# A change to a kernel

A Trainium2 kernel in raw Bass. Each change is traced through the code before it is run; then its result is given, and at the end why.

## The inputs

From the reference program:

~~~python
D_MODEL = 1024
BATCH = 1
SEQ = 1024
DEPTH = 2
DEC_BATCH = 8
DEC_SEQ = 4
PAST_LEN = 256
PAGE_SIZE = 128
N_A_LAYERS = DEPTH // 2
N_B_LAYERS = DEPTH - N_A_LAYERS
D_RNN = D_MODEL
N_RG_BLOCKS = 8
RG_BLOCK = D_RNN // N_RG_BLOCKS
RG_CONV_W = 4
RG_C = 8.0
HEAD_DIM = 64
N_HEADS = D_MODEL // (2 * HEAD_DIM)
D_K = N_HEADS * 2 * HEAD_DIM
D_V = N_HEADS * 2 * HEAD_DIM
ATTN_SCALE = HEAD_DIM ** -0.5
D_FF = 3 * D_MODEL
FFN_CONV_W = 3
N_BUCKETS = 32
MAX_DISTANCE = 128
Q_BLOCK = 128
EPS = 1e-6
NEG_INF = -1e30
kernel_name = 'yoco_rglru_diffattn_step'
~~~

The reference program's inputs, by name, type and shape:

~~~text
x_prompt: float32 [1, 1024, 1024]
x_sample: float32 [8, 4, 1024]
state_rglru_h: float32 [1, 8, 1024]
state_rglru_conv: float32 [1, 8, 3, 1024]
state_ffn_conv: float32 [2, 8, 2, 6144]
cache_k: float32 [20, 128, 8, 2, 64]
cache_v: float32 [20, 128, 8, 128]
page_table: int32 [8, 2]
rel_bias: float32 [32, 8]
norm_mix: float32 [2, 1024]
norm_ffn: float32 [2, 1024]
final_norm: float32 [1024]
rg_w_in: float32 [1, 1024, 2048]
rg_conv_w: float32 [1, 4, 1024]
rg_conv_b: float32 [1, 1024]
rg_w_a: float32 [1, 8, 128, 128]
rg_b_a: float32 [1, 1024]
rg_w_x: float32 [1, 8, 128, 128]
rg_b_x: float32 [1, 1024]
rg_lambda: float32 [1, 1024]
rg_w_out: float32 [1, 1024, 1024]
kv_norm: float32 [1024]
w_kv: float32 [1024, 2048]
attn_w_q: float32 [1, 1024, 1024]
lam_q1: float32 [1, 64]
lam_k1: float32 [1, 64]
lam_q2: float32 [1, 64]
lam_k2: float32 [1, 64]
attn_subln: float32 [1, 128]
attn_w_o: float32 [1, 1024, 1024]
ffn_w_up: float32 [2, 1024, 6144]
ffn_conv_w: float32 [2, 3, 6144]
ffn_conv_b: float32 [2, 6144]
ffn_w_down: float32 [2, 3072, 1024]
~~~

## The kernel

This version passes the check below. Parts that the changes do not touch are left out, as marked.

~~~python
from contextlib import ExitStack
import numpy as np
import concourse.bass as bass
from concourse import mybir
P = 128
D = 1024
KT = D // P
SEQ = 1024
NB, NS = 8, 4
TS = NB * NS
T = SEQ + TS
NCH = 3
CH = T // NCH
# ... lines 14 to 18 left out
HD = 64
DFF = 3072
FT = DFF // P
GROUPS = FT // 2
RW = 4
FW = 3
# ... lines 25 to 168 left out
C_RGB = C_RGW + RW * KT
# ... lines 170 to 179 left out
QUARTERS = 4
# ... lines 181 to 236 left out
BANK, TURN = places()
FINAL = 5 * KT
FLO = (0, 400, 800)
FW_ = (400, 400, 256)
def final_cols(c):
    return slice(FLO[c], FLO[c] + FW_[c])
def root_cols(c):
    return slice(FLO[c] // QUARTERS, (FLO[c] + FW_[c]) // QUARTERS)
# ... lines 245 to 248 left out
def program(nc, I, O, S):
# ... lines 250 to 252 left out
    with ExitStack() as ctx:
        top = [(nc.sbuf_base + 63) // 64 * 64]
        def at(name, shape, dt, offset):
            assert offset + 4 * int(np.prod(shape[1:])) <= nc.sbuf_usable_end, name
            return nc.alloc_sbuf_tensor_at(name, shape, dt, offset=offset)
# ... lines 258 to 274 left out
        COL = sb("columns", [P, NCOL])
        ONES = sb("ones", [P, P])
        IDENT = sb("ident", [P, P])
        PICK = sb("first_rows", [P, P])
        EPSC = sb("eps", [P, 1])
        CARRY = sb("carriers", [P, 15])
        HBA = sb("half_b_a", [P, KT])
        HBX = sb("half_b_x", [P, KT])
        SP2 = sb("softplus_twice", [P, KT])
        SPM = sb("softplus_minus_4", [P, KT])
        SPT = sb("softplus_tmp", [P, 4, KT])
        NLAM = sb("neg_lambda", [P, 4])
        SUBG = sb("subln_scaled", [P, 1])
# ... lines 288 to 295 left out
        RINV = sb("inverse_rms", [P, T])
        l0 = top[0]
        LINEW = 1088
        Z = [sb(f"line{i}", [P, LINEW]) for i in range(7)]
        sb("behind_lines", [P, 192])
        c0 = top[0]
        XC1 = sb("xc1", [P, LINEW])
# ... lines 303 to 320 left out
        CONVT = at("conv_tmp", [P, LINEW], F32,
                   n0 - 4 * LINEW)
# ... lines 323 to 326 left out
        def region(lo, hi):
            o = [lo]
            def place(name, shape, dt=F32):
                t = at(name, shape, dt, o[0])
                o[0] += (4 * int(np.prod(shape[1:])) + 31) // 32 * 32
# ... lines 332 to 337 stand in the diff
        W2LO = [wr(f"last_w_lo{s}", [P, KT, P], F32R) for s in range(2)]
        er = region(l0 + 7 * 4 * LINEW, f0)
        tiles_at = [region(h1, n0)] * 6 + [region(l0, l0 + 2 * 4 * LINEW)] * 6 + [er] * 12
        SHI, SLO = {}, {}
        for n, (j, s, low) in enumerate((j, s, low) for s in (1, 2, 3) for j in range(4) for low in range(2)):
            (SLO if low else SHI)[s, j] = tiles_at[n](f"s{s}_{'lo' if low else 'hi'}{j}", [P, CH], F32R)
# ... lines 344 to 349 left out
        zr, cr, fr = region(l0, c0), region(c0, c1), region(g0, end)
        RT = at("roots_by_third", [P, CH], F32, l0 + 5 * 4 * LINEW)
        RQ = at("roots_by_quarter", [P, QT + TS], F32, l0 + 3 * 4 * LINEW)
        QHI, QLO, KHI, KLO = ([] for _ in range(4))
        for p, place in enumerate((xr, yr)):
            for name, hi, lo in (("q", QHI, QLO), ("k", KHI, KLO)):
                hi.append(place(f"{name}_high{p}", [P, SEQ], F32R))
                lo.append(place(f"{name}_low{p}", [P, SEQ], F32R))
        KC = xr("k_pages", [P, NB * NPG, PAGE])
        VC = xr("v_pages", [P, NB * NPG, P])
        KS = xr("k_sample", [P, TS])
# ... lines 361 to 373 left out
        SMK = cr("sample_mask", [P, TS + 2])
        OQ = fr("o_q", [P, 2, 8, P])
        OSM = fr("o_sample", [P, NH, TS])
        OSQ = fr("o_sample_sq", [P, NH, TS])
        SW = fr("sample_w_t", [P, NPG, TS])
        SWN = fr("sample_w_new_t", [P, TS])
        SOUT = fr("sample_out", [P, SBB, P])
        SC1 = fr("sample_c1", [P, NPG, TS])
        SCN = fr("sample_c1_new", [TS, TS])
# ... lines 383 to 387 left out
        PS = ctx.enter_context(nc.psum_tensor("psum", [P, 8, 512], F32))
# ... lines 389 to 396 left out
        sq_done, sum_done, sum_mm, root_done = (
            sem(n) for n in ("sq_done", "sum_done", "sum_mm", "root_done"))
# ... lines 399 to 405 left out
        line_mm, line_read, row_out, line_out = (
            sem(n) for n in ("line_mm", "line_read", "row_out", "line_out"))
# ... lines 408 to 411 left out
        FULL = dict(u_state=2 * FT, u_used=2 * FT, tap_done=2 * FT, vc_ready=FT, gc_ready=FT, gg_ready=FT, hf_ready=FT,
                    hh_ready=FT, hl_ready=FT, tail_out=16, op_hi=len(OP), op_lo=LOWS["op_lo"], dve_lo=LOWS["dve_lo"], mm=len(STEP),
# ... lines 414 to 421 left out
            def at(self, name, n):
                return FSEMS[name], n + self.l * FULL[name]
# ... lines 424 to 443 left out
        pick_set, quarter_ready, spread_mm, spread_read = (
            sem(n) for n in ("pick_set", "quarter_ready", "spread_mm", "spread_read"))
        third_ready, third_mm, third_read = (
            sem(n) for n in ("third_ready", "third_mm", "third_read"))
# ... lines 448 to 460 left out
        def as_acc(line):
            return line.rearrange("p (c t) -> p c t", c=NCH)
# ... lines 463 to 517 left out
                wait_half(eng, l, op)
        def first_third(line):
            return line[:, FW - 1:FW - 1 + CH]
        def h_hi(f):
# ... lines 522 to 527 stand in the diff
            eng.wait_ge(ev_done, EV[e] + 1)
        def wait_event_read(eng, *e):
            eng.wait_ge(ev_free[BANK[e]], TURN[e] + 1)
        def wait_weights_read(eng, g):
# ... lines 532 to 550 left out
        def _(sp):
# ... lines 552 to 554 left out
            def pairs(lo, hi):
                for u in range(lo, hi):
# ... lines 557 to 612 left out
            def sample_bias(h):
                for r in range(NS):
                    off = REL0 - PAST - r
                    sp.dma_start(SBI[r:P:NS, TS:SCOLS + NS],
# ... lines 617 to 671 left out
            for c, lo in ((c, lo) for c in range(NCH) for lo in range(0, KT, 2)):
# ... lines 673 to 675 left out
                sp.dma_start(O["y"][:, lo:hi, cols], X[:, lo:hi, cols]).then_inc(y_out, 16)
            sp.wait_ge(y_out, 16 * NCH * KT // 2)
# ... lines 678 to 682 left out
        def _(pool):
            pool.memset(ONES[:, :], 1.0).then_inc(pool_const, 1)
            pool.memset(EPSC[:, :], EPS).then_inc(pool_const, 1)
# ... lines 686 to 742 left out
            def split_scaled(n):
                u = U_A + n
                s = u % 2
                if n < 2:
                    pool.wait_ge(*FS[0].at("mm", max(SLOTS_END[2 * n:2 * n + 2])))
# ... lines 748 to 762 left out
            def low_qk(n):
                h, k = divmod(n, 3)
                hi, lo = ((QHI, QLO), (KHI, KLO))[k]
                pool.wait_ge(qkh_done, 2 * h + k + 1)
                pool.tensor_tensor(lo[h % 2][:, :], RAW[n % 2][:, 0:SEQ], hi[h % 2][:, :].bitcast(F32),
# ... lines 768 to 786 left out
        def _(pe):
            def product(s, k, a, hi, lo, start, stop, whi=WHI, wlo=WLO):
                for c in range(NCH):
                    for w, r, first, final in ((whi, hi, True, False), (wlo, hi, False, False),
                                               (whi, lo, False, True)):
# ... lines 792 to 795 left out
            def unit(u, a, lows=None, release=False):
                pe.wait_ge(w_lo, whole(u))
                wait_room(pe, a)
                if lows is None and not release:
                    s = u % 2
                    for c in range(NCH):
                        cols = slice(c * CH, (c + 1) * CH)
# ... lines 803 to 809 left out
                for k in range(KT):
                    if lows is not None:
                        pe.wait_ge(nlo_done, lows + k + 1)
                    last = product(u % 2, k, a, XNH[:, k, :], XNL[:, k, :], k == 0, k == KT - 1)
                    if release and k < KT - 1:
# ... lines 815 to 830 stand in the diff
                pe.wait_ge(dve_const, 1)
                for c in range(2):
                    last = pe.matmul(PS[0:NH, 6 + c, :], TAB[:, :], HOT[:, c * 512:(c + 1) * 512],
                                     start=True, stop=True)
# ... lines 835 to 844 left out
            def first(j, ks):
                for k in ks:
                    for w, r in ((WHI, XNH), (WLO, XNH), (WHI, XNL)):
# ... lines 848 to 854 left out
                        for c in range(NCH):
# ... lines 856 to 867 left out
            norm_sum(0)
# ... lines 869 to 898 left out
            def ffn(l, norm, a_end):
                q = FS[l]
                def block(z, op, k, hi, lo, start):
# ... lines 902 to 904 left out
                    return pe.matmul(out, op_hi(op)[:, k, :], lo, start=False, stop=True, skip_group_check=True)
                def ready(op):
                    wait_low(pe, l, op)
                def straight(f, val):
                    if f:
                        pe.wait_ge(*q.at("k_read", 2 * f - 1 + val))
                    for k in range(KT):
# ... lines 912 to 915 left out
                        if k % 4 == 3:
                            last.then_inc(q["mm"], 1)
                def part(z, op, hi, lo, start):
                    ready(op)
                    for k in range(4):
                        last = block(z, op, k, hi[k], lo[k], start and k == 0)
                    last.then_inc(q["mm"], 1)
# ... lines 923 to 929 left out
                        pe.wait_ge(*q.at("s_lo", S_AT[3, s]))
                def pair(f):
                    a = up_banks(f)
# ... lines 933 to 939 stand in the diff
                            pe.wait_ge(*q.at("a_read", 2))
                        else:
                            pe.wait_ge(*q.at("x_read", outs_before(f)))
# ... lines 943 to 976 left out
                def first_pair():
                    wait_read(pe, a_end - 2)
                    def tiles(val, half, thirds):
                        op = (("b12", "b22") if val else ("b11", "b21"))[half], 0
                        ready(op)
                        for k in range(4 * half, 4 * half + 4):
                            if not val:
                                pe.wait_ge(*q.at("xl", k + 1))
                            for c in thirds:
                                cols = slice(c * CH, (c + 1) * CH)
                                last = block((2, 5, 7)[c] if val else (0, 1, 6)[c], op, k % 4, XNH[:, k, cols],
                                             XNL[:, k, cols], k == 0)
                        return last
# ... lines 990 to 999 stand in the diff
                        pe.wait_ge(*q.at(what, n))
                def down(g, outs, pair_before):
                    for o in outs:
# ... lines 1003 to 1017 left out
                        for c in range(NCH):
# ... lines 1019 to 1025 left out
                        last.then_inc(q["mm"], 1)
# ... lines 1027 to 1042 left out
            for k in range(KT):
                last = product((U_A + 1) % 2, k, A_A + 1, XNH[:, k, :], XNL[:, k, :], k == 0,
                               k == KT - 1)
                if k == 6:
                    pe.wait_ge(root_done, 4)
                    pe.wait_ge(sum_done, (KT - 1) * 3)
                    for c in range(NCH):
                        sums = pe.matmul(PS[32 * c:32 * (c + 1), 6, 0:CH], ONES[:, 0:32],
                                         Z[2][:, c * CH:(c + 1) * CH], start=True, stop=True)
                    sums.then_inc(sum_mm, 1)
# ... lines 1053 to 1059 stand in the diff
                    last = pe.matmul(PS[:, (6, 7, 2)[c], 0:CH], PICK[rows, :], RT[rows, :],
                                     start=True, stop=True)
                last.then_inc(third_mm, 1)
            pos = [0]
            def fill(n):
                for j in range(pos[0], min(pos[0] + n, PRODUCTS)):
                    q, k = divmod(j, KT)
                    m, c = divmod(q, NCH)
# ... lines 1068 to 1075 left out
                    s, cols = (U_A + m) % 2, slice(c * CH, (c + 1) * CH)
# ... lines 1077 to 1089 left out
            def scores(g):
# ... lines 1091 to 1101 left out
                for b in range(0, n, 512):
                    w = min(512, n - b)
                    for j, (q, k) in enumerate(((QHI, KHI), (QLO, KHI), (QHI, KLO))):
                        for c in range(2):
                            rows = slice(c * HD, (c + 1) * HD)
                            last = pe.matmul(PS[:, 2 + 2 * c + b // 512, 0:w],
                                             q[p][rows, i * P:(i + 1) * P], k[p][rows, b:b + w],
# ... lines 1109 to 1139 left out
            def sample_scores(h):
# ... lines 1141 to 1144 left out
                for bb in range(SBB):
                    for j in range(SG):
                        b = SG * bb + j
                        pe.matmul(PS[32 * j:32 * (j + 1), z, 0:TS], QP[:, 32 * b:32 * (b + 1)], KS[:, :],
                                  start=(bb == 0), stop=(bb == SBB - 1))
                for bb in range(SBB):
                    for j in range(SG):
                        b = SG * bb + j
                        last = pe.matmul(PS[32 * j:32 * (j + 1), z, TS:SCOLS],
# ... lines 1154 to 1157 left out
            def sample_weights(h):
                z = open_event("weights", h)
                pe.transpose(PS[0:TS, z, 3 * P:4 * P], RAW[(3 * h + 2) % 2][:, SEQ:T], IDENT[:, :])
                pe.wait_ge(spn_done, h + 1)
                pe.transpose(PS[0:TS, z, 0:P], SPR[:, 0:TS], IDENT[:, :])
                for g in range(NPG):
                    last = pe.transpose(PS[:, z, (g + 1) * P:(g + 2) * P],
                                        SPR[:, TS + g * P:TS + (g + 1) * P], IDENT[:, :])
# ... lines 1166 to 1191 left out
            def project(k, j, chunks):
# ... lines 1193 to 1195 left out
                for c in chunks:
                    cols = slice(c * CH, (c + 1) * CH)
# ... lines 1198 to 1203 left out
                                     start=False, stop=(k == KT - 1))
                if k == KT - 1:
                    last.then_inc(acc_done, 1)
# ... lines 1207 to 1213 stand in the diff
                if g >= 2:
                    turn_weights(g - 2)
                if g >= 3:
# ... lines 1217 to 1236 left out
            pe.matmul(PS[:, z, 0:NH * TS], ONES[:, :], OSQ[:, :, :].rearrange("p h t -> p (h t)"),
# ... lines 1238 to 1253 left out
            project(6, 0, range(NCH))
# ... lines 1255 to 1258 left out
            project(7, 0, range(NCH))
            for k in range(6, NH):
                project(k, 1, range(NCH))
# ... lines 1262 to 1292 left out
            def final_sums(c, z, line, first, end):
                n = FW_[c] // QUARTERS
                for j in range(QUARTERS):
                    lo = FLO[c] + n * j
                    last = pe.matmul(PS[32 * j:32 * (j + 1), z, 0:n], ONES[:, 0:32],
                                     line[:, lo:lo + n], start=first, stop=end)
                if end:
                    last.then_inc(fin_mm, 1)
            def final_spread(c, z):
                pe.wait_ge(fin_inv, c + 1)
                pe.wait_ge(picks_set, 1 + QUARTERS)
                n = FW_[c] // QUARTERS
                for j in range(QUARTERS):
# ... lines 1306 to 1308 left out
            pe.wait_ge(root_done, 8)
# ... lines 1310 to 1330 left out
        def _(act):
            step = Steps(act, act_step)
            def square(r, k):
                if k >= 2:
                    act.wait_ge(sum_done, (KT - 1) * r + max(1, k - 2))
                act.activation(squares(r, k), X[:, k, :], ACT.Square).then_inc(sq_done, 1)
            def high(gain, k):
# ... lines 1338 to 1344 stand in the diff
                act.activation(RINV[:, SEQ:T], PS[:, y, lo:lo + TS], ACT.Sqrt, bias=EPSC[:, :],
                               scale=1.0 / D).then_inc(root_done, 1)
            def norm_after_units(l, r, a0, gain, released):
                q = FS[l]
                def base(j):
                    act.activation(STMP[j][:, 0], X[:, j, CH:2 * CH], ACT.Copy, scale=col(gain + j)
                                   ).then_inc(q["s_base"], 1)
                def s_high(j, s):
                    act.wait_ge(*q.at("s_sum", 4 * j + s))
                    out = SHI[s, j] if s == 4 else SHI[s, j][:, :]
                    act.activation(out, STMP[j][:, s % 4], ACT.Copy).then_inc(q["s_hi"], 1)
                def row_high(k):
                    act.activation(XNH[:, k, :], X[:, k, :], ACT.Copy, scale=col(gain + k)).then_inc(q["xh"], 1)
# ... lines 1358 to 1376 left out
                row_high(KT - 1)
                act.activation(CARRY[:, 11 + 2 * l:12 + 2 * l], EPSC[:, :], ACT.Sqrt)
                for op in (("b12", 0), ("b22", 0)):
# ... lines 1380 to 1394 stand in the diff
                act.activation(op_hi(op) if out is None else out, op_src(op), ACT.Copy).then_inc(FS[l]["op_hi"], 1)
            def top(l, op):
                if l and op[:2] == ("d", GROUPS - 1):
                    act.wait_ge(*FS[l].at("mm", STEP["p4", FT - 1] + 1))
                    wait_src(act, l, op)
                    weights_top(l, op, last_hi(op[2]))
                else:
                    act.wait_ge(*FS[l].at("mm", SLOT[op][1]))
                    wait_src(act, l, op)
                    weights_top(l, op)
            def copied(l, f, step):
                act.wait_ge(*FS[l].at("mm", STEP[step, f] + 1))
                z = up_banks(f) + (step == "p5")
                to = {"p1": Z[2][:, 0:CH], "p5": Z[4][:, FW - 1 + CH:FW - 1 + 2 * CH], "p6": Z[4][:, FW - 1:FW - 1 + CH]}
                act.activation(to[step], PS[:, z, 0:CH], ACT.Copy).then_inc(FS[l]["copied"], 1)
            act.wait_ge(pool_const, 4)
            act.activation(CARRY[:, 10:11], EPSC[:, :], ACT.Copy)
            def raw(n):
                act.wait_ge(sum_done, KT - 1)
                wait_acc(act, acc_rec(n))
                act.activation(as_acc((Z[1], Z[3])[n][:, 0:T]), acc(acc_rec(n)), ACT.Copy
                               ).then_inc(acc_free[acc_rec(n) % 2], 1)
            def bias_line():
                act.wait_ge(line_mm, 1)
                act.activation(BLN[:, 0:SEQ].rearrange("h (c n) -> h c n", c=2), PS[0:NH, 6:8, :],
                               ACT.Copy, scale=-1.0).then_inc(line_read, 1)
                act.wait_ge(line_read, 1)
                act.wait_ge(dve_const, 3)
                act.dma_start(S["row"], BLN[:, :]).then_inc(row_out, 16)
            def weights_high(u):
# ... lines 1425 to 1430 left out
                act.activation(WHI[:, s], WRAW[:, s], ACT.Copy).then_inc(w_hi, 1)
# ... lines 1432 to 1439 left out
            act.activation(SPT[:, 1], SPT[:, 0], ACT.Exp, scale=-1.0).then_inc(act_const, 1)
            root(0)
# ... lines 1442 to 1447 left out
            def tap(n):
                act.wait_ge(rec_used, n + 1)
                act.activation(samples(Z[4], RW - 1)[:, :, 0:RW - 1], RST[:, n], ACT.Copy
# ... lines 1451 to 1457 left out
                act.activation(taps_line(n)[:, 0:m], Z[4][:, 0:m], ACT.Identity, scale=col(C_RGW + n),
                               bias=col(C_RGB + n)).then_inc(rec_tap, 1)
            def xc_high(n):
# ... lines 1461 to 1463 left out
                act.activation(XCH[:, :], XCS[n % 2][:, 0:T], ACT.Copy).then_inc(xch_ready, 1)
# ... lines 1465 to 1468 left out
            def tanh_a(n):
# ... lines 1470 to 1474 left out
                act.activation(as_acc(Z[6][:, 0:T]), acc(acc_diag(n)), ACT.Tanh, scale=0.5,
                               bias=HBA[:, n:n + 1]).then_inc(acc_free[acc_diag(n) % 2], 1)
            def tanh_x(n):
                wait_acc(act, acc_diag(n) + 1)
                act.wait_ge(h_done, n + 1)
                act.activation(as_acc(Z[1][:, 0:T]), acc(acc_diag(n) + 1), ACT.Tanh, scale=0.5,
                               bias=HBX[:, n:n + 1]).then_inc(acc_free[(acc_diag(n) + 1) % 2], 1)
            def decay(n):
                wait_read(act, acc_diag(n))
                act.activation(Z[2][:, 0:T], Z[6][:, 0:T], ACT.Tanh, scale=SP2[:, n:n + 1],
                               bias=SP2[:, n:n + 1]).then_inc(s_ready, 1)
                act.activation(Z[3][:, 0:T], Z[6][:, 0:T], ACT.Exp, scale=SPM[:, n:n + 1],
                               bias=SPM[:, n:n + 1]).then_inc(exp_ready, 1)
            def decay_root(n):
                act.wait_ge(s_ready, n + 1)
                act.activation(Z[2][:, 0:T], Z[2][:, 0:T], ACT.Sqrt).then_inc(sqrt_ready, 1)
# ... lines 1491 to 1493 left out
            def y_high(k):
                act.wait_ge(y_done, k + 1)
                act.wait_ge(xn_free, k + 1) if k < KT - 1 else wait_acc(act, acc_gate(KT - 1))
                act.activation(XNH[:, k, :], Y[:, k, :], ACT.Copy).then_inc(nhi_done, 1)
# ... lines 1498 to 1549 left out
            def ffn(l):
                q = FS[l]
                m = SEQ + NB * (FW - 1 + NS)
                def state(f, v):
                    if f:
                        act.wait_ge(*q.at("u_used", 2 * f - 1 + v))
                    act.activation(samples(Z[4 + v], FW - 1)[:, :, 0:FW - 1], FST[:, v * FT + f], ACT.Copy
                                   ).then_inc(q["u_state"], 1)
                def tap(f, v):
# ... lines 1559 to 1563 left out
                    act.activation((Z[6], Z[3])[v][:, 0:m], Z[4 + v][:, 0:m], ACT.Identity,
                                   scale=col(w), bias=col(w + FW * 2 * FT)).then_inc(q["tap_done"], 1)
# ... lines 1566 to 1568 left out
                def high_h(f):
                    act.wait_ge(*q.at("hf_ready", f + 1))
                    if f == FT - 1:
                        act.wait_ge(*q.at("mm", STEP["p4", f] + 1))
                    elif f >= 3:
                        act.wait_ge(*q.at("mm", STEP["d", (f - 3) // 2, KT - 1] + 1))
                    act.activation(h_hi(f), Z[2][:, 0:T], ACT.Copy).then_inc(q["hh_ready"], 1)
# ... lines 1576 to 1634 left out
            for k in range(KT):
                act.wait_ge(*FS[0].at("x_read", KT * (GROUPS - 1) + k + 1))
                act.activation(XNH[:, k, :], X[:, k, :], ACT.Copy).then_inc(nhi_done, 1)
            act.dma_start(S["x"], X[:, :, :]).then_inc(x_out, 16)
            for k in range(KT):
                square(2, k)
            wait_acc(act, A_A)
            act.activation(as_acc(RAW[0][:, :]), acc(A_A), ACT.Copy).then_inc(acc_free[A_A % 2], 1)
# ... lines 1643 to 1649 stand in the diff
                h, k = divmod(n, 3)
                wait_raw(act, n)
                if h >= 2:
# ... lines 1653 to 1655 left out
                act.activation((QHI, KHI)[k][h % 2][:, :], RAW[n % 2][:, 0:SEQ], ACT.Copy
                               ).then_inc(qkh_done, 1)
            def sample_queries(h):
# ... lines 1659 to 1662 left out
                for c in range(2):
                    q = slice(c * HD, (c + 1) * HD)
                    for bb in range(SBB):
                        o = bb * (P + NS) + 8 * c
                        new = RAW[3 * h % 2][q, SEQ + bb * SG * NS:SEQ + (bb + 1) * SG * NS]
                        last = act.activation(
                            QP[q, o:o + P].rearrange("p (j y) -> p j y", j=SG)[:, :, 0:NS],
                            new.rearrange("p (j s) -> p j s", j=SG), ACT.Copy)
                last.then_inc(qs_done, 1)
            def keys_out(h):
# ... lines 1673 to 1676 left out
                act.activation(KS[:, :], RAW[n % 2][:, SEQ:T], ACT.Copy).then_inc(ks_done, 1)
            def values_out(h):
# ... lines 1679 to 1681 left out
                for half in range(2):
                    wait_event(act, "v", h, half)
                    act.activation(V[h % 2][:, 4 * half:4 * half + 4, :].rearrange("p t e -> p (t e)"),
                                   PS[:, bank(("v", h, half)), :], ACT.Copy
                                   ).then_inc(ev_free[BANK["v", h, half]], 1)
            def weights_back(g):
# ... lines 1688 to 1690 left out
                for half in range(halves(g)):
                    e = ("w", g, half)
                    wait_event(act, *e)
                    lo, hi = 512 * half, min(n, 512 * half + 512)
                    act.activation(WTS[g % 2][:, lo:hi], PS[:, bank(e), 0:hi - lo], ACT.Copy
                                   ).then_inc(ev_free[BANK[e]], 1)
            def exponentials(g):
                h, i = g // 8, tile_of(g)
                for c in range(2):
                    act.wait_ge(ttr_done, 2 * g + c + 1)
                    pr = PR[c][g % (4 - 2 * c)][:, 0:(i + 1) * P]
                    act.activation(pr, pr, ACT.Exp, scale=-1.0, bias=MX[:, g % 4, c:c + 1],
# ... lines 1703 to 1710 left out
            def deviation(h):
                act.wait_ge(var_done, h + 1)
                act.activation(SM[:, 2], SM[:, 1], ACT.Sqrt, scale=1.0 / P).then_inc(std_done, 1)
            def output_back(h, half):
# ... lines 1715 to 1718 left out
                act.activation(OTB[half][:, :], PS[:, bank(e), :], ACT.Copy,
                               scale=SUBG[:, :]).then_inc(ev_free[BANK[e]], 1)
# ... lines 1721 to 1723 left out
            def output_high(h, half):
                e = ("ot", h, half)
                wait_event(act, *e)
                act.activation(XNH[:, h, 512 * half:512 * (half + 1)], PS[:, bank(e), :], ACT.Copy,
                               scale=SUBG[:, :]).then_inc(nhi_done if half else oth_done, 1)
            def sample_exponentials(h):
                wait_event_read(act, "scores", h)
                act.activation(SPR[:, :], SPR[:, :], ACT.Exp, scale=-1.0, bias=SST[:, 0:1],
                               accum_out=SST[:, 1:2]).then_inc(sexp_done, 1)
            def sample_second(h):
# ... lines 1734 to 1737 left out
                for g in range(NPG + 1):
                    rows = TS if g == 0 else P
                    out = SCN[:, :] if g == 0 else SC1[:, g - 1, :]
                    act.activation(out.rearrange("p (j r) -> p j r", j=SG),
                                   PS[0:rows, bank(e), g * P:(g + 1) * P].rearrange(
# ... lines 1743 to 1750 left out
            def sample_back(h):
# ... lines 1752 to 1755 left out
                act.activation(SOUT[:, :, :].rearrange("p b e -> p (b e)"), PS[:, bank(e), 0:SBB * P],
                               ACT.Copy).then_inc(ev_free[BANK[e]], 1)
# ... lines 1758 to 1807 left out
            act.activation(OSQ[:, :, :].rearrange("p h t -> p (h t)"),
                           PS[:, bank(("squares",)), 0:NH * TS], ACT.Sqrt,
                           scale=1.0 / P, bias=EPSC[:, :]).then_inc(ev_free[BANK["squares",]], 1)
            weights_back(STEPS - 1)
            act.wait_ge(son_done, 1)
            act.activation(XNH[:, :, SEQ:T], OSM[:, :, :], ACT.Copy, scale=SUBG[:, :]
# ... lines 1814 to 1830 left out
            def final_root(c, z):
                act.wait_ge(fin_mm, c + 1)
                act.activation(RQ[:, root_cols(c)], PS[:, z, 0:FW_[c] // QUARTERS], ACT.Sqrt,
                               bias=EPSC[:, :], scale=1.0 / D).then_inc(fin_root, 1)
            act.activation(CARRY[:, 9:10], EPSC[:, :], ACT.Sqrt)
            for c in range(NCH):
# ... lines 1837 to 1844 left out
        def _(dve):
            step = Steps(dve, dve_step)
            MUL, ADD, SUB = ALU.mult, ALU.add, ALU.subtract
            def conv_first(src, tmp, taps, bias, hist):
                n = SEQ + NB * (hist + NS)
                if bias is not None:
                    step(dve.tensor_scalar(tmp[:, 0:n], src[:, 0:n], taps[0], bias, MUL, ADD))
# ... lines 1852 to 1861 left out
            def evac_line(a, line, hist, i=None, m=0):
# ... lines 1863 to 1865 left out
                dve.tensor_tensor(line[:, hist:hist + c2].rearrange("p (c t) -> p c t", c=2),
                                  PS[:, b:b + 2, 0:CH],
                                  RINV[:, 0:c2].rearrange("p (c t) -> p c t", c=2), MUL)
                dve.tensor_tensor(line[:, hist + c2:hist + SEQ], PS[:, b + 2, 0:left],
                                  RINV[:, c2:SEQ], MUL)
                dve.tensor_tensor(samples(line, hist)[:, :, hist:hist + NS],
                                  PS[:, b + 2, left:CH].rearrange("p (b s) -> p b s", b=NB),
                                  RINV[:, SEQ:T].rearrange("p (b s) -> p b s", b=NB), MUL
                                  ).then_inc(acc_free[a % 2], 1)
            def evac(a, line, i=None, m=0):
                wait_acc(dve, a, i, m)
                dve.tensor_tensor(as_acc(line), acc(a), as_acc(RINV[:, :]), MUL
                                  ).then_inc(acc_free[a % 2], 1)
            def add_square(r, k):
                if k:
                    dve.wait_ge(sq_done, KT * r + k + 1)
                    if k > 1:
                        dve.wait_ge(sum_done, (KT - 1) * r + k - 1)
                    dve.tensor_tensor(Z[2][:, 0:T], squares(r, 0) if k == 1 else Z[2][:, 0:T],
                                      squares(r, k), ADD).then_inc(sum_done, 1)
            def low(m, gain, k):
# ... lines 1887 to 1892 stand in the diff
            def low_plain(done, k):
                dve.wait_ge(nhi_done, done + k + 1)
                dve.tensor_tensor(XNL[:, k, :], X[:, k, :], XNH[:, k, :].bitcast(F32), SUB
                                  ).then_inc(nlo_done, 1)
# ... lines 1897 to 1905 left out
            dve.memset(PICK[:, :], 0.0).then_inc(pick_set, 1)
            dve.wait_ge(pick_set, 1)
            for j in range(QUARTERS):
                dve.memset(PICK[32 * j:32 * j + 1, :], 1.0).then_inc(pick_set, 1)
# ... lines 1910 to 1931 left out
            step(dve.reciprocal(TT, TT))
# ... lines 1933 to 1935 left out
            inverse(0)
# ... lines 1937 to 1950 left out
            def scaled_line(n):
                src = (TI, A_)[n]
                wait_read(dve, acc_rec(n))
                dve.tensor_tensor(REC[:, RW - 1:RW - 1 + SEQ], src[:, 0:SEQ], RINV[:, 0:SEQ], MUL)
                dve.tensor_tensor(samples(REC, RW - 1)[:, :, RW - 1:RW - 1 + NS],
                                  src[:, SEQ:T].rearrange("p (b s) -> p b s", b=NB),
                                  RINV[:, SEQ:T].rearrange("p (b s) -> p b s", b=NB), MUL
# ... lines 1958 to 2102 left out
            def norm_after_units(l, r, a0, gain):
# ... lines 2104 to 2115 left out
                def s_low(j, s):
                    dve.wait_ge(*q.at("s_hi", S_AT[j, s]))
                    hi, lo = (SHI[s, j], SLO[s, j]) if s == 4 else (SHI[s, j][:, :], SLO[s, j][:, :])
                    dve.tensor_tensor(lo, STMP[j][:, s % 4], hi.bitcast(F32), SUB).then_inc(q["s_lo"], 1)
# ... lines 2120 to 2139 left out
                    row_low(k)
                add_to_x(a0 + KT - 1, KT - 1)
                for s in (1, 2, 3):
                    s_low(2, s)
# ... lines 2144 to 2149 stand in the diff
                if l == 0:
# ... lines 2151 to 2157 stand in the diff
                c, o = final_piece(n)
                x = X[:, o, final_cols(c)]
                dve.wait_ge(fin_done, n + 1)
                dve.tensor_tensor(x, PS[:, n % 6, 0:FW_[c]], x, ADD).then_inc(fin_read, 1)
            def x_add(l, g, o):
                dve.wait_ge(*FS[l].at("mm", STEP["d", g, o] + 1))
# ... lines 2164 to 2166 left out
            def ffn(l, s_low):
                q = FS[l]
                h0, left = FW - 1, SEQ - 2 * CH
                def plain_third(f, v):
                    line = Z[4 + v]
                    dve.wait_ge(*q.at("mm", STEP[("k1b" if v else "k2b") if f else ("g2" if v else "v2"), f] + 1))
# ... lines 2173 to 2175 left out
                    dve.tensor_tensor(line[:, h0 + 2 * CH:h0 + SEQ], PS[:, z, 0:left], RINV[:, 2 * CH:SEQ], MUL)
                    dve.tensor_tensor(samples(line, h0)[:, :, h0:h0 + NS],
                                      PS[:, z, left:CH].rearrange("p (b s) -> p b s", b=NB),
                                      RINV[:, SEQ:T].rearrange("p (b s) -> p b s", b=NB), MUL
                                      ).then_inc(q["k_read"], 1)
                def gate_first(f):
                    line = Z[5][:, h0:h0 + CH]
                    dve.wait_ge(*q.at("copied", copies(f, "p1")))
                    dve.wait_ge(*q.at("mm", STEP["p2", f] + 1))
# ... lines 2185 to 2187 left out
                    step(dve.tensor_tensor(line, line, RINV[:, 0:CH], MUL))
                def value_first(f):
                    line = Z[4][:, h0:h0 + CH]
                    dve.wait_ge(*q.at("copied", copies(f, "p6")))
                    dve.wait_ge(*q.at("mm", STEP["p3", f] + 1))
                    dve.tensor_tensor(line, line, PS[:, up_banks(f) + 1, 0:CH], ADD).then_inc(q["b_read"], 1)
                def value_second(f):
                    line = Z[4][:, h0 + CH:h0 + 2 * CH]
                    dve.wait_ge(*q.at("copied", copies(f, "p5")))
                    dve.wait_ge(*q.at("mm", STEP["p7", f] + 1))
                    dve.tensor_tensor(line, line, PS[:, up_banks(f), 0:CH], ADD).then_inc(q["a_read"], 1)
                def value_scaled(f):
# ... lines 2200 to 2202 left out
                    step(dve.tensor_tensor(both, both, RINV[:, 0:2 * CH], MUL))
                def gate_second(f):
                    dve.wait_ge(*q.at("mm", STEP["p4", f] + 1))
                    dve.tensor_tensor(Z[5][:, h0 + CH:h0 + 2 * CH], PS[:, up_banks(f), 0:CH], RINV[:, CH:2 * CH],
                                      MUL).then_inc(q["a_read"], 1)
                def first_thirds(v, banks, read):
                    dve.wait_ge(*q.at("mm", STEP["g2" if v else "v2", 0] + 1))
                    for c in range(2):
                        dve.tensor_tensor(Z[4 + v][:, h0 + c * CH:h0 + (c + 1) * CH], PS[:, banks[c], 0:CH],
                                          RINV[:, c * CH:(c + 1) * CH], MUL).then_inc(q[read[c]], 1)
# ... lines 2213 to 2322 left out
            dve.memset(VS[:, :], 0.0).then_inc(q_zero, 1)
            dve.memset(SWN[:, :], 0.0).then_inc(q_zero, 1)
            dve.wait_ge(mask_in, 16)
            step(dve.scalar_tensor_tensor(CROW[:, :], SMK[:, TS + 1:TS + 2], NLAM[:, 3:4],
# ... lines 2327 to 2335 stand in the diff
            evac(A_A + 1, RAW[1][:, :])
            def low_first(n):
                hi, lo = ((QHI, QLO), (KHI, KLO))[n]
                dve.wait_ge(qkh_done, n + 1)
                dve.tensor_tensor(lo[0][:, :], RAW[n][:, 0:SEQ], hi[0][:, :].bitcast(F32), SUB
# ... lines 2341 to 2354 left out
            def evac_chunks(upto):
                for q in range(taken[0], upto):
                    m, c = divmod(q, NCH)
                    n = m + 2
                    cols = slice(c * CH, (c + 1) * CH)
# ... lines 2360 to 2362 left out
                    if n % 3 == 0:
                        dve.scalar_tensor_tensor(RAW[n % 2][:, cols], PS[:, chunk_bank(q), 0:CH], -HD ** -0.5,
                                                 RINV[:, cols], MUL, MUL).then_inc(raw_done, 1)
                    else:
                        dve.tensor_tensor(RAW[n % 2][:, cols], PS[:, chunk_bank(q), 0:CH], RINV[:, cols], MUL
# ... lines 2368 to 2396 left out
            def combine(g):
# ... lines 2398 to 2402 left out
                step(dve.reciprocal(SM[:, 3, 0:1], SSUM[:, h % 2, 1, i:i + 1]))
# ... lines 2404 to 2415 left out
            def scaled(h):
                dve.wait_ge(std_done, h + 1)
                step(dve.reciprocal(SM[:, 2], SM[:, 2]))
# ... lines 2419 to 2421 left out
            def sample_biases(h):
                dve.wait_ge(sb_in, 16 * NS * (h + 1))
                dve.tensor_tensor(SBI[:, 0:TS].rearrange("p (b s) -> p b s", b=NB),
                                  SBI[:, SCOLS:SCOLS + NS].unsqueeze(1).to_broadcast([P, NB, NS]),
                                  SMK[:, 0:TS].rearrange("p (b s) -> p b s", b=NB), ADD
# ... lines 2427 to 2546 left out
            def final_inverse(c):
                dve.wait_ge(fin_root, c + 1)
                dve.reciprocal(RQ[:, root_cols(c)], RQ[:, root_cols(c)]).then_inc(fin_inv, 1)
# ... lines 2550 to 2622 left out
def kernel(x_prompt, x_sample, state_rglru_h, state_rglru_conv, state_ffn_conv, cache_k, cache_v,
# ... lines 2624 to 2643 left out
    columns = cols(
        f["norm_mix"][0], f["norm_ffn"][0], f["kv_norm"], f["norm_mix"][1], f["norm_ffn"][1],
        f["final_norm"], *f["rg_conv_w"][0], f["rg_conv_b"][0], f["rg_b_a"][0], f["rg_b_x"][0],
        f["rg_lambda"][0], f["attn_subln"][0], *f["ffn_conv_w"][0], f["ffn_conv_b"][0],
        *f["ffn_conv_w"][1], f["ffn_conv_b"][1])
# ... lines 2649 to 2668 left out
    I = {k: nc.dram_tensor(f"in_{k}", v.shape, dt.from_np(v.dtype), kind="ExternalInput").ap()
         for k, v in inputs.items()}
    O = {k: nc.dram_tensor(f"out_{k}", s, dt.float32, kind="ExternalOutput").ap()
         for k, s in _OUTPUTS.items()}
    S = {k: nc.dram_tensor(f"scratch_{k}", s, dt.float32, kind="Internal").ap()
         for k, s in {"x": (P, KT, T), "row": (NH, LINE), "line": (NH, P * LINE),
                       "o": (P, NH, SEQ)}.items()}
# ... lines 2676 to 2678 left out
    def rows(a):
# ... lines 2680 to 2690 left out
~~~

## The check

Each version is built for the chip and then run in the instruction-level simulator with its race detector on. The run must end, and the outputs must be finite and agree with the reference within bounds. A version can fail by a data race, a semaphore race, a deadlock, NaN or inf, wrong values, a read of memory that it has not written, or a refusal by the build. The simulator fills memory that was never written with NaN and refuses most reads of bytes that still belong to an earlier tile. The race detector takes semaphore waits and drains, with what follows from them, as order. Queue order serves between TensorE's matmuls and transposes, except in the row-tile case below; on another engine it does not order a compute instruction's write after an earlier compute instruction's read, whatever the distance. It also counts as data races, when nothing orders them, two engines on one PSUM bank and 32-partition quadrant, reads included; two matmuls from different row tiles of one tiling mode into one bank and quadrant; and two Pool instructions in which different Q7 cores both read or both write the same 16 partitions, the cores being counted from each operand's start partition. A wait on an engine's compute instruction covers its earlier compute instructions. Most reads of SBUF or PSUM bytes last written under another tensor's name are refused, padding included.

## Change 1, to the kernel above

~~~diff
--- before.py
+++ after.py
@@ -332,6 +332,7 @@
                 assert o[0] <= hi, name
                 return t
             return place
+        SROOT = at("roots_in_sum_line", [P, CH], F32, l0 + 2 * 4 * LINEW)
         PICKS = at("first_rows_apart", [P, QUARTERS, P], F32, l0 + 4 * 4 * LINEW)
         wr = region(n0, n1)
         W2HI = [wr(f"last_w_hi{s}", [P, KT, P], F32R) for s in range(2)]
@@ -522,6 +523,10 @@
             return XNH[:, KT - 1, :] if f == FT - 1 else HHI[:, f % 3, :]
         def h_lo(f):
             return XNL[:, KT - 1, :] if f == FT - 1 else HLO[:, f % 3, :]
+        def spread_pieces():
+            b = SEQ - 2 * CH >> 1
+            return [(0, PS[:, 3, 0:CH], 0, CH), (1, PS[:, 4, 0:CH], 0, CH), (2, PS[:, 3, CH:CH + b], 0, b),
+                    (2, PS[:, 4, CH:CH + b], b, b), (2, PS[:, 0, CH:CH + TS], 2 * b, TS)]
         def squares(r, k):
             return Z[(3, 6)[k % 2] if r % 2 else k % 2][:, 0:T]
         def wait_event(eng, *e):
@@ -815,16 +820,28 @@
                         last.then_inc(xn_free, 1)
                 last.then_inc(acc_done, 1)
             def norm_sum(r):
-                z, y, lo = (6, 2, CH) if r == 0 else (3, 5, CH)
-                if r:
-                    pe.wait_ge(root_done, 2 * r)
-                if r == 1:
-                    pe.wait_ge(line_read, 1)
+                z, y, lo = 6, 2, CH
                 pe.wait_ge(sum_done, (KT - 1) * (r + 1))
                 pe.matmul(PS[:, z, :], ONES[:, :], Z[2][:, 0:512], start=True, stop=True)
                 pe.matmul(PS[:, z + 1, :], ONES[:, :], Z[2][:, 512:SEQ], start=True, stop=True)
                 pe.matmul(PS[:, y, lo:lo + TS], ONES[:, :], Z[2][:, SEQ:T], start=True, stop=True
                           ).then_inc(sum_mm, 1)
+            def norm_thirds(r):
+                pe.wait_ge(root_done, 2 * r)
+                if r == 1:
+                    pe.wait_ge(line_read, 1)
+                pe.wait_ge(sum_done, (KT - 1) * (r + 1))
+                for c in range(NCH):
+                    last = pe.matmul(PS[32 * c:32 * (c + 1), 3, 0:CH], ONES[:, 0:32],
+                                     Z[2][:, c * CH:(c + 1) * CH], start=True, stop=True)
+                last.then_inc(sum_mm, 1)
+            def norm_spread(r):
+                pe.wait_ge(pick_set, 1 + QUARTERS)
+                pe.wait_ge(third_ready, r)
+                for c, out, lo, n in spread_pieces():
+                    rows = slice(32 * c, 32 * (c + 1))
+                    last = pe.matmul(out, PICK[rows, :], SROOT[rows, lo:lo + n], start=True, stop=True)
+                last.then_inc(third_mm, 1)
             def bias_line():
                 pe.wait_ge(root_done, 2)
                 pe.wait_ge(tab_in, 32)
@@ -933,7 +950,7 @@
                     b, c = a + 1, a + 2
                     def p1():
                         if f == 1:
-                            pe.wait_ge(root_done, 2 * norm + 2)
+                            pe.wait_ge(third_read, 2 * norm)
                         elif half_down(f - 1):
                             pe.wait_ge(*q.at("x_read", outs_before(f) - 1))
                         elif f == 2:
@@ -990,10 +1007,9 @@
                     tiles(0, 0, range(NCH)).then_inc(q["mm"], 1)
                     tiles(0, 1, range(NCH)).then_inc(q["mm"], 1)
                     wait_read(pe, a_end - 1)
-                    norm_sum(norm)
-                    tiles(1, 0, (0, 2))
-                    pe.wait_ge(root_done, 2 * norm + 2)
-                    tiles(1, 0, (1,)).then_inc(q["mm"], 1)
+                    norm_thirds(norm)
+                    tiles(1, 0, range(NCH)).then_inc(q["mm"], 1)
+                    norm_spread(norm)
                     tiles(1, 1, range(NCH)).then_inc(q["mm"], 1)
                 def free_of_pair(f):
                     for what, n in (("a_read", 2 * f + 2), ("b_read", f + 1), ("c_read", f + 1)):
@@ -1053,7 +1069,7 @@
             last.then_inc(acc_done, 1)
             def spread_roots():
                 pe.wait_ge(pick_set, 1 + QUARTERS)
-                pe.wait_ge(third_ready, 1)
+                pe.wait_ge(third_ready, 2)
                 wait_read(pe, A_A)
                 for c in range(NCH):
                     rows = slice(32 * c, 32 * (c + 1))
@@ -1207,7 +1223,7 @@
             fill(KT)
             spread_roots()
             fill(LEAD - KT)
-            pe.wait_ge(third_read, 2)
+            pe.wait_ge(third_read, 4)
             for g in range(STEPS):
                 h, t = divmod(g, 8)
                 scores(g)
@@ -1338,7 +1354,12 @@
                 act.activation(XNH[:, k, :], X[:, k, :], ACT.Copy, scale=col(gain + k)
                                ).then_inc(nhi_done, 1)
             def root(r):
-                z, y, lo = (6, 2, CH) if r == 0 else (3, 5, CH)
+                if r:
+                    act.wait_ge(sum_mm, r + 1)
+                    act.activation(SROOT[0:32 * NCH, :], PS[0:32 * NCH, 3, 0:CH], ACT.Sqrt,
+                                   bias=EPSC[0:32 * NCH, :], scale=1.0 / D).then_inc(root_done, 2)
+                    return
+                z, y, lo = 6, 2, CH
                 act.wait_ge(sum_mm, r + 1)
                 act.activation(RINV[:, 0:SEQ].rearrange("p (b t) -> p b t", b=2), PS[:, z:z + 2, :],
                                ACT.Sqrt, bias=EPSC[:, :], scale=1.0 / D).then_inc(root_done, 1)
@@ -1380,15 +1401,19 @@
                     act.wait_ge(acc_done, a0 + KT)
                     wait_src(act, l, op)
                     weights_top(l, op)
+                root(r)
                 for s in (2, 1, 3):
                     s_high(3, s)
                 top(l, ("b11", 1))
                 top(l, ("b21", 1))
-                root(r)
                 act.activation(CARRY[:, 12 + 2 * l:13 + 2 * l], EPSC[:, :], ACT.Gelu_apprx_tanh)
                 act.wait_ge(*q.at("mm", STEP["v1", 0] + 1))
                 for j in range(4):
                     s_high(j, 4)
+                    if j == 0:
+                        act.wait_ge(third_mm, r)
+                        act.activation(RINV[:, 0:2 * CH].rearrange("p (c t) -> p c t", c=2), PS[:, 3:5, 0:CH], ACT.Copy
+                                       ).then_inc(third_read, 1)
             def weights_top(l, op, out=None):
                 if OP[op] == EARLY:
                     act.wait_ge(*FS[l].at("op_lo", EARLY))
@@ -1643,7 +1668,7 @@
             act.wait_ge(sum_mm, 3)
             act.activation(RT[0:32 * NCH, :], PS[0:32 * NCH, 6, 0:CH], ACT.Sqrt, bias=EPSC[0:32 * NCH, :],
                            scale=1.0 / D).then_inc(root_done, 2)
-            act.wait_ge(third_mm, 1)
+            act.wait_ge(third_mm, 2)
             act.activation(RINV[:, 0:2 * CH].rearrange("p (b t) -> p b t", b=2), PS[:, 6:8, 0:CH], ACT.Copy
                            ).then_inc(third_read, 1)
             def high_qk(n):
@@ -1887,6 +1912,15 @@
                 dve.wait_ge(nhi_done, KT * m + k + 1)
                 dve.scalar_tensor_tensor(XNL[:, k, :], X[:, k, :], col(gain + k),
                                          XNH[:, k, :].bitcast(F32), MUL, SUB).then_inc(nlo_done, 1)
+            def inverse_thirds(r):
+                dve.wait_ge(root_done, 2 * r + 2)
+                dve.reciprocal(SROOT[0:32 * NCH, :], SROOT[0:32 * NCH, :]).then_inc(third_ready, 1)
+            def inverse_spread(r):
+                dve.wait_ge(third_mm, r)
+                dve.tensor_copy(RINV[:, 2 * CH:SEQ].rearrange("p (c t) -> p c t", c=2),
+                                PS[:, 3:5, CH:CH + (SEQ - 2 * CH) // 2])
+                dve.tensor_copy(RINV[:, SEQ:T], PS[:, 0, CH:CH + TS]).then_inc(third_read, 1)
+                dve.wait_ge(third_read, 2 * r)
             def inverse(r):
                 dve.wait_ge(root_done, 2 * r + 2)
                 step(dve.reciprocal(RINV[:, :], RINV[:, :]))
@@ -2144,6 +2178,7 @@
                 add_square(r, KT - 1)
                 row_low(KT - 1)
                 s_sums(3)
+                inverse_thirds(r)
                 for s in (2, 1, 3):
                     s_low(3, s)
                 weight_low(l, ("b11", 1))
@@ -2151,7 +2186,7 @@
                     dve.wait_ge(rg_out, 32)
                 first_sums(l, 1)
                 weight_low(l, ("b21", 1))
-                inverse(r)
+                inverse_spread(r)
                 return s_low
             first_lows = norm_after_units(0, 1, A_OUT, C_GFFN0)
             def final_add(n):
@@ -2327,9 +2362,9 @@
                                           SMK[:, TS:TS + 1], MUL, ADD))
             dve.wait_ge(root_done, 6)
             dve.reciprocal(RT[0:32 * NCH, :], RT[0:32 * NCH, :]).then_inc(third_ready, 1)
-            dve.wait_ge(third_mm, 1)
+            dve.wait_ge(third_mm, 2)
             dve.tensor_copy(RINV[:, 2 * CH:T], PS[:, 2, 0:CH]).then_inc(third_read, 1)
-            dve.wait_ge(third_read, 2)
+            dve.wait_ge(third_read, 4)
             wait_read(dve, A_A)
             dve.scalar_tensor_tensor(RAW[0][:, :], RAW[0][:, :], -HD ** -0.5, RINV[:, :], MUL, MUL
                                      ).then_inc(q0_ready, 1)
~~~

### Trace

**Step 1. The hunks in order.**
- `SROOT`: a new [128, 352] fp32 name at l0 + 2 lines, the bytes of `Z[2]`.
- `spread_pieces()`: five (row group, PSUM output, source column, width) tuples in banks 3, 4 and 0.
- PE `norm_sum`: loses its r>0 branch. `norm_thirds` (bank 3, three column quadrants, `sum_mm`) and `norm_spread` (`third_ready`, `third_mm`) are new.
- `p1` at f == 1: waits `third_read` 2·norm in place of `root_done`.
- `first_pair`: `norm_thirds`, `tiles(1, 0, all)`, `norm_spread`.
- Attention: `third_ready` 1→2, `third_mm` 1→2, `third_read` 2→4.
- ACT `root(r)`: for r>0 writes `SROOT` from bank 3, `root_done` +2; it moves ahead of `s_high(3, s)`.
- ACT after `s_high(0, 4)`: copies banks 3:5, columns 0:CH, into `RINV[:, 0:704]`.
- DVE: `inverse_thirds` and `inverse_spread` replace `inverse(r)`.

**Step 2. Space and names of `SROOT`.** Its 352·4 = 1408 bytes lie inside a line of 1088·4 = 4352, so no space is added. ACT writes `SROOT[0:96]` after `act.wait_ge(sum_mm, r + 1)`, and `norm_thirds` puts that increment on the last of its three matmuls reading `Z[2]`, so the overwrite follows those reads. DVE inverts rows 0:96 in place after `root_done` 2r+2, and PE reads rows 0:96 after `third_ready` r. Every read is of bytes written under the name `SROOT`. Columns: 0:352 written; the pieces read 0:352, 0:352, 0:160, 160:320, 320:352. All is covered.

**Step 3. Counts.** Norms are r = 0, 1 (first FFN), 2 (attention), 3 (second FFN, from the `norm` indices). `root_done` rises by 2 each: 2, 4, 6, 8; `sum_mm` by 1: 1, 2, 3, 4. `third_ready` and `third_mm` reach 1 at r=1, 2 in attention, 3 at r=3; `third_read` reaches 2, 4, 6. The new constants 2, 2 and 4 in attention match, and `k == 6: pe.wait_ge(root_done, 4)` still means r=1 is finished.

**Step 4. Can the moved `root` deadlock?** ACT now stops at `sum_mm` r+1 before `s_high(3, ...)`. PE raises it after `tiles(0, 0)`, `tiles(0, 1)`, `wait_read(pe, a_end - 1)` and `sum_done`. `tiles(0, ...)` needs ops `("b11", 0)` and `("b21", 0)` and the `xl` counts; `row_high(KT - 1)` precedes `root`, and on DVE `add_square(r, KT - 1)` and `row_low(KT - 1)` precede `inverse_thirds`. PE then needs the `b12`, `b22` ops, tops of which stand before `root` in ACT. ACT's `third_mm` wait comes after `v1`, which PE finishes before `norm_spread`; that waits for DVE's `inverse_thirds`, which needs only `root_done`. The printed lines show no cycle; some schedule lines are left out.

**Step 5. PSUM extents.** b = (1024 − 704) >> 1 = 160, since `-` binds tighter than `>>`. Bank 3 gets columns 0:352 and 352:512, bank 4 the same, bank 0 gets 352:384. Each output stays in its 512-column bank. `norm_thirds` wrote bank 3 partitions 0:96; ACT's root read it before `third_ready`, so the overwrite by `norm_spread` is ordered. The `tiles` banks are 0, 1, 6 and 2, 5, 7. Bank 0 holds a finished gate third in columns 0:352; `start=True` clears bits, not data, as the Trainium skill says of PSUM, so that third survives.

**Step 6. Which row tiles write which bank in `norm_spread`?** The operands are `PICK[rows, :]` and `SROOT[rows, ...]` with `rows = slice(32 * c, 32 * (c + 1))`, so K = 32 and the row tile is c. The output is all 128 partitions.
- piece 1: c=0, bank 3, 0:352
- piece 2: c=1, bank 4, 0:352
- piece 3: c=2, bank 3, 352:512
- piece 4: c=2, bank 4, 352:512
- piece 5: c=2, bank 0, 352:384

Does anything order piece 1 against piece 3? Both are on the PE queue with no wait between them; only the last carries `then_inc(third_mm, 1)`. They are row tiles 0 and 2 of one 32-row mode, writing bank 3 in all four quadrants. The Trainium skill's PSUM page says that different row tiles may not access one bank at the same time and that software must synchronise them; disjoint columns do not help, as conflicts go by bank and quadrant. Queue order does not serve in the check across row tiles of one tiling mode that write one bank and quadrant. Pieces 2 and 4 meet in bank 4 the same way, row tiles 1 and 2. The older `spread_roots` put each c into its own bank, `(6, 7, 2)[c]`, so it never met this. The suspicion holds: a race.

**Step 7. Who reads banks 3 and 4 afterwards?** ACT: `act.wait_ge(third_mm, r)` then `PS[:, 3:5, 0:CH]`. DVE: `dve.wait_ge(third_mm, r)` then `PS[:, 3:5, CH:CH + (SEQ - 2 * CH) // 2]`. Both wait for the same increment, and neither waits for the other before reading; DVE's `dve.wait_ge(third_read, 2 * r)` comes after its own read. Two engines are on the same bank and quadrants, which counts even for reads: the PSUM page reports ScalarE-read against VectorE-read as a collision, disjoint columns included. In attention the split was banks 6:8 for ACT and 2 for DVE, hence clean. A second race stands here.

**Step 8. Remaining places.** `RINV` writes are disjoint: ACT 0:704, DVE 704:1024 and 1024:1056. DVE waits for `third_read` 2r before going on, which covers both writers; its tail increment also covers its earlier copy. `p1` for f == 1 waits for the same 2·norm, so no overwrite of the bank precedes those reads there. The operands are legal: partition starts 0, 32, 64, fp32 PSUM reads by ACT and DVE with one PSUM input, equal shapes 2×352 and 2×160.

**Step 9. Weighing.** Space, names, counts and waits close. The matmuls of `norm_spread` are met first, at r = 1: row tiles 0 and 2 into bank 3 with nothing between them, on every schedule. The ACT and DVE reads of banks 3:5 follow, also unordered. The values themselves would be right, so neither NaN nor wrong numbers is expected ahead. The forecast is a data race on PSUM.

Verdict before the run: it fails with a data race (chance of passing: 3 in 100).

### Result

The version failed with a data race.

~~~text
PsumBankConflict: PSUM bank conflict (core 0): PE WRITE(psum) and the earlier PE WRITE(psum) both use PSUM bank 3, partitions 0-31, and nothing orders them: the earlier instruction is PE instruction #1989 and engine PE is only synchronized with PE instructions through #1952. PSUM collision: two Tensor Engine matmuls from different row tiles (stationary operands at SBUF partitions 0 and 64, tiling mode 32x128) write the same PSUM bank quadrant (partitions 0-127 and 0-127) without ordering. The PE array runs different row tiles of one tiling mode concurrently; on trn2 this is NRT error 1004 (PSUM_COLLISION) at 4 or more fp32 columns per matmul and silently wrong sums at 1-2 columns.
Prior Instruction I-5297 :  PE Matmult wait:S[third_ready]>=1 out=[dt.float32@psum_set+1536:[[4096, 128], [1, 352]]] in=[dt.float32@roots_in_sum_line_105_set:[[352, 32], [1, 352]], dt.float32@first_rows_59_set:[[128, 32], [1, 128]]] start_tensor_calc=True stop_tensor_calc=True tile_size=(32, 128) tile_position=(0, 0) 
Current Instruction I-5299 :  PE Matmult out=[dt.float32@psum_set+1888:[[4096, 128], [1, 160]]] in=[dt.float32@roots_in_sum_line_105_set+22528:[[352, 32], [1, 160]], dt.float32@first_rows_59_set+8192:[[128, 32], [1, 128]]] start_tensor_calc=True stop_tensor_calc=True tile_size=(32, 128) tile_position=(64, 0) 
~~~

## Trying a fix

Step 6 found it: I-5297 is piece 1 (row tile 0, bank 3, 352 columns), I-5299 piece 3 (row tile 64, 160 columns). Step 7's shared reads remain behind it. Moving the c=2 pieces to finished banks 0, 1 and 6 separates both writers and readers.

~~~diff
--- before.py
+++ after.py
@@ -526,6 +526,6 @@
         def spread_pieces():
             b = SEQ - 2 * CH >> 1
-            return [(0, PS[:, 3, 0:CH], 0, CH), (1, PS[:, 4, 0:CH], 0, CH), (2, PS[:, 3, CH:CH + b], 0, b),
-                    (2, PS[:, 4, CH:CH + b], b, b), (2, PS[:, 0, CH:CH + TS], 2 * b, TS)]
+            return [(0, PS[:, 3, 0:CH], 0, CH), (1, PS[:, 4, 0:CH], 0, CH), (2, PS[:, 0, CH:CH + b], 0, b),
+                    (2, PS[:, 1, CH:CH + b], b, b), (2, PS[:, 6, CH:CH + TS], 2 * b, TS)]
         def squares(r, k):
             return Z[(3, 6)[k % 2] if r % 2 else k % 2][:, 0:T]
@@ -1919,6 +1919,6 @@
                 dve.wait_ge(third_mm, r)
                 dve.tensor_copy(RINV[:, 2 * CH:SEQ].rearrange("p (c t) -> p c t", c=2),
-                                PS[:, 3:5, CH:CH + (SEQ - 2 * CH) // 2])
-                dve.tensor_copy(RINV[:, SEQ:T], PS[:, 0, CH:CH + TS]).then_inc(third_read, 1)
+                                PS[:, 0:2, CH:CH + (SEQ - 2 * CH) // 2])
+                dve.tensor_copy(RINV[:, SEQ:T], PS[:, 6, CH:CH + TS]).then_inc(third_read, 1)
                 dve.wait_ge(third_read, 2 * r)
             def inverse(r):
~~~

Bank 3 now receives only c=0, bank 4 only c=1, and banks 0, 1 and 6 only c=2. ACT reads 3:5 and DVE reads the other three. The gate groups there are closed, so cleared bits cost no data; widths 160, 160 and 32 fit behind column 352. Counts stay unchanged. The remaining risk is a left-out early reader of banks 0, 1 or 6, or a schedule cycle; a pass is likely. Chance of passing: 82 in 100.

The patched version passed the check.

The pass confirms that giving each row tile its own banks removes the conflict; the patched version was not run on a chip. It cures the fault by placement and adds no wait. It gives up no part of the change, but uses the free columns of banks 1 and 6 as well as bank 0. The regrouped DVE reads were not tested alone.

## Why change 1 failed

The deciding rule is on the Trainium skill's PSUM page: different row tiles may not write one bank and quadrant at once, and software must order them or keep them apart; disjoint columns do not help. Before the change, `spread_roots` was protected by its own bank for each c.

The fault is real on a chip too: the message gives error 1004 at 4 or more columns, and these matmuls have 352 and 160.

The trace in hindsight. The forecast was right, by the true cause; Step 6 decided it.

Recounted: b = (1024 − 704) >> 1 = 160; columns of the last third 0:160, 160:320, 320:352; `third_read` 2, 4, 6. Step 3 is loose in one place: after the change `root_done` 4 marks only the square root of r=1 in `SROOT`, and the copies into `RINV` are marked by `third_read` 2.

Step 7's second fault follows from the printed lines but was not run, since the matmuls stop the check first. The patched version does not have it: ACT reads banks 3 and 4, DVE banks 0, 1 and 6. Step 4 rested partly on left-out schedule lines; the patched version, which keeps that order of waits, ran to its end.

To carry over. When matmuls of one tiling mode use different row tiles, list the PSUM bank and quadrants of each against its row tile, and require separate banks or quadrants, one row tile for both, a completion wait or an explicit drain wherever two row tiles share a bank and quadrant, however disjoint the columns. List the engines that read or write each bank in the same way.
